# A change to a kernel

A Trainium2 kernel in raw Bass. Each change is traced through the code before it is run; then its result is given, and at the end why.

## The inputs

From the reference program:

~~~python
D_MODEL = 1024
BATCH = 1
SEQ = 512
DEPTH = 2
N_META = 16
NORM_EPS = 1e-6
SSM_D_INNER = 2 * D_MODEL
SSM_HEAD_DIM = 64
SSM_HEADS = SSM_D_INNER // SSM_HEAD_DIM
SSM_GROUPS = 4
SSM_HEADS_PER_GROUP = SSM_HEADS // SSM_GROUPS
SSM_STATE = 128
SSM_CONV = 4
SSM_CHUNK = 256
SSM_CONV_DIM = SSM_D_INNER + 2 * SSM_GROUPS * SSM_STATE
SSM_IN_DIM = SSM_D_INNER + SSM_CONV_DIM + SSM_HEADS
SB_HEAD_DIM = 64
SB_HEADS = D_MODEL // SB_HEAD_DIM
SB_WIDTH = SB_HEADS * SB_HEAD_DIM
SB_Q_BLOCK = 128
D_FF = 256 * ((8 * D_MODEL // 3 + 255) // 256)
FFN_CONV = 3
CHUNK = 64
LEFT_CHUNKS = 8
BAND = LEFT_CHUNKS + 1
ATTN_HEAD_DIM = 64
ATTN_HEADS = D_MODEL // ATTN_HEAD_DIM
MAX_REL = 256
DN_HEAD_DIM = 128
DN_HEADS = D_MODEL // DN_HEAD_DIM
DN_WIDTH = DN_HEADS * DN_HEAD_DIM
CONV_K = 4
D_FF_2 = 4 * D_MODEL
EPS = 1e-6
N_MIXERS = 2
N_ATTN_LAYERS = (DEPTH + 1) // 2
N_DN_LAYERS = DEPTH // 2
_drawn_inputs = setup_inputs
def setup_inputs(seed=0):
    out = dict(first_inputs(seed))
    for name, value in second_inputs(seed + 1).items():
        if name != "x":
            out[name + "_2"] = value
    return out
def setup_inputs(seed=0):
    import zlib
    import numpy as np
    out = dict(_drawn_inputs(seed))
    spreads = {}
    factors = {'kv_norm': 4.79,
     'sb_norm': 8.0,
     'ffn_norm': 2.884,
     'ffn_conv_b': 2.796,
     'attn_norm_2': 8.0,
     'attn_rel_bias_2': 4.111,
     'dn_norm_2': 3.619,
     'dn_head_norm_2': 6.276,
     'mlp_norm_2': 3.118,
     'final_norm_2': 2.872}
    for name, (base, spread) in spreads.items():
        noise = np.random.default_rng([zlib.crc32(name.encode()), seed]).standard_normal(out[name].shape)
        drawn = base * np.exp(spread * noise) if base else spread * noise
        out[name] = jnp.asarray(drawn.astype(out[name].dtype))
    for name, factor in factors.items():
        out[name] = (out[name] * factor).astype(out[name].dtype)
    return out
~~~

## The kernel

This version passes the check below. Parts that the changes do not touch are left out, as marked.

~~~python
from contextlib import ExitStack
import concourse.bass as bass
from concourse import mybir
F32 = mybir.dt.float32
F32R = mybir.dt.float32r
ACT = mybir.ActivationFunctionType
ALU = mybir.AluOpType
AX = mybir.AxisListType.X
P = 128
D = 1024
KT = D // P
META = 16
SEQ = 512
LA = META + SEQ
EPS = 1e-6
SSM_IN = 2048
# ... lines 17 to 54 left out
SLAB0, TILE0, TILES, KGS = {}, {}, {}, {}
_s = _t = 0
for _name, _tiles, _kgs in STAGES:
    SLAB0[_name], TILE0[_name], TILES[_name], KGS[_name] = _s, _t, _tiles, _kgs
# ... lines 59 to 63 left out
CONV0 = {"ffn0": 96, "ffn1": 96 + 132, "dn_in": 96 + 264}
MID0 = {"ffn0": 0, "ffn1": FT, "mlp0": 2 * FT, "mlp1": 2 * FT + MT}
LBLK = [(128 * i, min(P, LA - 128 * i), LA - 128 * i) for i in range(5)]
# ... lines 67 to 73 left out
def build_program(nc, slabs, params, x_in, rel_in, consts_in, out):
    ctx = ExitStack()
    with ctx:
        sems = {}
        def S(name):
            if name not in sems:
                sems[name] = ctx.enter_context(nc.semaphore(name))
            return sems[name]
# ... lines 82 to 101 left out
        X, X0 = place("mix_x", [P, 16, LA])
        B, B0 = place("mix_b", [P, 5, D])
# ... lines 104 to 107 left out
        v_tmp = sb("v_tmp", KT, LA, at=M0)
# ... lines 109 to 124 left out
        cacc, CACC_AT = place("conv_acc", [P, 2, LA])
# ... lines 126 to 145 left out
        def ps_tile(slot, T):
            return ps[:, 2 * slot:2 * slot + 2, 0:T // 2] if T > SEQ else ps[:, 2 * slot, 0:SEQ]
        def halves(T):
            return ((0, T // 2), (T // 2, T // 2)) if T > SEQ else ((0, SEQ),)
        def cut(ap, T):
            return ap.rearrange("p (a b) -> p a b", a=2) if T > SEQ else ap
        def hv(kt, T):
            return h[:, kt, LA - T:LA]
# ... lines 154 to 156 left out
            return S("tile_taken"), 2 + TILE0[NORM_AFTER[n]] + kt + 1
        def slab_hi(act, s, i=0):
            n = s + AHEAD
            act.wait_ge(S(f"w_loaded{n % RING}"), 16 * (n // RING + 1) + 16 * i)
            act.activation(w_high[:, n % RING, :], w_raw[:, n % RING, :], ACT.Copy).then_inc(S("w_hi"), 1)
        def slab_lo(dve, s, i=0):
            n = s + AHEAD
            dve.wait_ge(S("w_hi"), n + 1 + 4 * i)
            dve.tensor_tensor(w_low[:, n % RING, :], w_raw[:, n % RING, :],
                              w_high[:, n % RING, :].bitcast(F32), ALU.subtract).then_inc(S("w_lo"), 1)
        def lows_begin(eng, name):
            eng.wait_ge(S("w_lo"), SLAB0[name] + AHEAD)
        def lows_pool(pool, name):
            lows_begin(pool, name)
            steps(pool, name, lambda j, i: slab_lo(pool, SLAB0[name] + j, i))
# ... lines 172 to 180 left out
        def gemm(pe, name, hi, lo, T, blocks=KT, ready=None, between=None, norm=None):
            s0, t0, kgs = SLAB0[name], TILE0[name], KGS[name]
            def body(j, i):
                slot, kg = (s0 + j) % RING, j % kgs
                tslot = (t0 + j // kgs) % 2
                pe.wait_ge(S("w_lo"), s0 + j + 1 + 4 * i)
                if kg == 0:
                    pe.wait_ge(S("tile_taken"), t0 + j // kgs + 1 + (4 // kgs) * i)
                for b in range(blocks):
                    kb = kg * KT + b
                    if ready is not None and j < kgs:
# ... lines 192 to 194 left out
                    end = kg == kgs - 1 and b == blocks - 1
# ... lines 196 to 198 left out
                mm.then_inc(S("slab_done"), 1)
            if norm is not None:
                n = TILES[name] * kgs
# ... lines 202 to 213 left out
            for j in range(TILES[name] * kgs):
                body(j, 0)
                between(j)
        def blocks_pe(pe, s, bank, hi, lo, b0, b1, k0, start, stop, T=LA):
# ... lines 218 to 226 left out
        def gemm_lead(pe, name, hi, lo, k, ready, T):
            s0, t0 = SLAB0[name], TILE0[name]
            def part(j, b0, b1):
                for b in range(b0, b1):
                    if j == 0:
                        pe.wait_ge(ready[0], ready[1] + b + 1)
                    mm = blocks_pe(pe, s0 + j, 2 * ((t0 + j) % 2), hi, lo, b, b + 1, b, b == 0, b == k - 1, T)
                return mm
            for j in range(2):
                pe.wait_ge(S("w_lo"), s0 + j + 1)
                pe.wait_ge(S("tile_taken"), t0 + j + 1)
                part(j, 0, k - 1)
            for j in range(2):
                part(j, k - 1, k).then_inc(S("slab_done"), 1)
            for j in range(2, KT):
                pe.wait_ge(S("w_lo"), s0 + j + 1)
                pe.wait_ge(S("tile_taken"), t0 + j + 1)
                part(j, 0, k).then_inc(S("slab_done"), 1)
        def taken(name, j, i, per=4):
            return 2 + TILE0[name] + j + 1 + per * i
        def take_scaled(dve, name, j, i, dst, T, scale=None):
            dve.wait_ge(S("slab_done"), SLAB0[name] + j + 1 + 4 * i)
            src = ps_tile((TILE0[name] + j) % 2, T)
            if scale is None:
                op = dve.tensor_tensor(cut(dst, T), src, cut(rstd[:, 0:T], T), ALU.mult)
            else:
                op = dve.scalar_tensor_tensor(cut(dst, T), src, scale, cut(rstd[:, 0:T], T), ALU.mult, ALU.mult)
            op.then_inc(S("tile_taken"), 1)
        def conv_taps(dve, name, j, i, width, wcol, conv0, T, skip=0):
            src, acc = pad[:, j % 2, :], cacc[:, j % 2, 0:T]
            off = 4 - width + skip
            dve.wait_ge(S("tile_taken"), taken(name, j, i))
            dve.tensor_scalar(acc, src[:, off:off + T], wcol(0), None, ALU.mult).then_inc(S("conv"), 1)
            for k in range(1, width):
                dve.wait_ge(S("conv"), conv0 + width * j + k + width * 4 * i)
                dve.scalar_tensor_tensor(acc, src[:, off + k:off + k + T], wcol(k), acc,
                                         ALU.mult, ALU.add).then_inc(S("conv"), 1)
# ... lines 264 to 267 left out
        def split_hi(act, n, xi, kt, gain, T, gk=0):
            sem, v = after_residual(n, kt)
            act.wait_ge(sem, v)
            act.activation(xh[:, kt, 0:T], hv(kt, T), ACT.Copy, scale=gain_col(gain, gk + kt))\
               .then_inc(S("x_hi"), 1)
        def split_lo(dve, xi, kt, gain, T, gk=0):
            dve.wait_ge(S("x_hi"), KT * xi + kt + 1)
            dve.scalar_tensor_tensor(xl[:, kt, 0:T], hv(kt, T), gain_col(gain, gk + kt),
                                     xh[:, kt, 0:T].bitcast(F32), ALU.mult, ALU.subtract).then_inc(S("x_lo"), 1)
        def residual_dve(dve, name, T, split=None, join=False):
            s0, kgs = SLAB0[name], KGS[name]
            for u in range(KT):
                for kg in range(kgs):
                    s = s0 + u * kgs + kg
                    if s + AHEAD < N_SLABS:
                        slab_lo(dve, s)
                dve.wait_ge(S("slab_done"), s0 + (u + 1) * kgs)
                dve.tensor_tensor(cut(hv(u, T), T), ps_tile((TILE0[name] + u) % 2, T), cut(hv(u, T), T),
                                  ALU.add).then_inc(S("tile_taken"), 1)
                if split and u >= 1:
                    split_lo(dve, split[0], u - 1, split[1], SEQ if join else T, split[2])
                    if join and u >= 2:
                        join_add(dve, u - 1)
            if split:
                split_lo(dve, split[0], KT - 1, split[1], SEQ if join else T, split[2])
            if join:
                join_add(dve, KT - 1)
        def join_square(act, u):
            if u >= 3:
                act.wait_ge(S("join_sum"), u - 2)
            dst = t1[:, 0, 0:SEQ] if u == 0 else cacc[:, u % 2, 0:SEQ]
            act.activation(dst, hv(u, SEQ), ACT.Square, scale=col("final_norm", u)).then_inc(S("join_sq"), 1)
        def join_add(dve, u):
# ... lines 301 to 303 left out
            dve.tensor_tensor(t1[:, 0, 0:SEQ], t1[:, 0, 0:SEQ], cacc[:, u % 2, 0:SEQ], ALU.add).then_inc(S("join_sum"), 1)
        def residual_act(act, name, T, n=None, split=None, join=False, first=0):
            s0, kgs = SLAB0[name], KGS[name]
            for u in range(KT):
                for kg in range(kgs):
                    s = s0 + u * kgs + kg
                    if s >= s0 + first and s + AHEAD < N_SLABS:
                        slab_hi(act, s)
# ... lines 312 to 317 left out
                elif n == 9:
# ... lines 319 to 324 left out
                    act.activation(hv(u, T), hv(u, T), ACT.Copy, scale=col("final_norm_2", u)).then_inc(S("y_gain"), 1)
        def square_of(kt):
            return sqa if kt == 0 else (sqb, rvar)[kt % 2]
        def square(act, n, kt, T):
            if kt == 0:
                act.wait_ge(S("stat_ready"), stat_no(n))
# ... lines 331 to 333 left out
            act.activation(square_of(kt)[:, 0:T], hv(kt, T), ACT.Square).then_inc(S("squares"), 1)
        def stats_pool(pool, n, T):
            for kt in range(1, KT if n < 9 else KT - 1):
# ... lines 337 to 339 left out
                pool.tensor_tensor(sqa[:, 0:T], sqa[:, 0:T], square_of(kt)[:, 0:T], ALU.add).then_inc(S("sumsq"), 1)
        def stats_pe(pe, n, T):
# ... lines 342 to 349 left out
            mm.then_inc(S("stat_ready"), 1)
        def stats_act(act, n, T):
            if n < 9:
                act.preload_act_table_set("natural_log_exp_and_others")
            act.wait_ge(S("stat_ready"), stat_no(n) + 1)
            act.activation(cut(rvar[:, 0:T], T), ps_tile(2, T), ACT.Ln, scale=1.0 / D, bias=eps_col[:])\
# ... lines 356 to 370 left out
        def ffn_dve(dve, layer, n, split):
# ... lines 372 to 375 left out
            for r, k in enumerate(FFN_ROUNDS):
                name = f"ffn{layer}_up{r}"
                conv0 = CONV0[f"ffn{layer}"] + 6 * pair
                mid0 = MID0[f"ffn{layer}"] + pair
                g0 = layer * FT + pair
                def hid_lo(q, i):
                    dve.wait_ge(S("mid_hi"), mid0 + q + 1 + 2 * i)
                    dve.tensor_tensor(tile_of(ml, q + 2 * i, TD), t1[:, q, 0:TD], tile_of(mh, q + 2 * i, TD).bitcast(F32),
                                      ALU.subtract).then_inc(S("mid_lo"), 1)
                def body(j, i):
# ... lines 386 to 388 left out
                    if r:
                        slab_lo(dve, SLAB0[name] + j, i)
# ... lines 391 to 393 left out
                    if j % 2:
                        dve.wait_ge(S("conv"), conv0 + 3 * (j + 1) + 12 * i)
                        dve.wait_ge(S("gate"), g0 + q + 1 + 2 * i)
                        dve.scalar_tensor_tensor(t1[:, q, 0:TD], cacc[:, 1, 0:TD], rcol("ffn_conv_b", tile, 4 * i),
                                                 t2[:, q, 0:TD], ALU.add, ALU.mult).then_inc(S("hidden"), 1)
# ... lines 399 to 405 left out
        def ffn_act(act, layer, n, n_next, split):
# ... lines 407 to 410 left out
            for r, k in enumerate(FFN_ROUNDS):
# ... lines 412 to 416 left out
                def body(j, i):
# ... lines 418 to 420 left out
                    if j % 2 == 0:
                        act.wait_ge(S("conv"), conv0 + 3 * (j + 1) + 12 * i)
                        act.activation(t2[:, q, 0:TD], cacc[:, 0, 0:TD], ACT.Silu,
                                       bias=rcol("ffn_conv_b", tile, 4 * i)).then_inc(S("gate"), 1)
                    else:
                        act.wait_ge(S("hidden"), g0 + q + 1 + 2 * i)
                        act.activation(tile_of(mh, q + 2 * i, TD), t1[:, q, 0:TD], ACT.Copy).then_inc(S("mid_hi"), 1)
# ... lines 428 to 435 left out
        def mlp_dve(dve, layer, n, split):
            stats_dve(dve, n)
            for r in range(MT // KT):
# ... lines 439 to 447 left out
                def body(j, i):
                    slab_lo(dve, SLAB0[name] + j, i)
                    dve.wait_ge(S("slab_done"), SLAB0[name] + j + 1 + 4 * i)
                    dve.scalar_tensor_tensor(t1[:, j % 2, 0:SEQ], ps_tile((TILE0[name] + j) % 2, SEQ), 0.0,
                                             rstd[:, 0:SEQ], ALU.max, ALU.mult).then_inc(S("tile_taken"), 1)
                    if j:
                        hid_lo(j - 1, i)
                    dve.wait_ge(S("tile_taken"), taken(name, j, i))
# ... lines 456 to 461 left out
        def mlp_act(act, layer, n, n_next, split):
            stats_act(act, n, SEQ)
            for r in range(MT // KT):
                name = f"mlp{layer}_up{r}"
                def body(j, i):
                    slab_hi(act, SLAB0[name] + j, i)
                    act.wait_ge(S("tile_taken"), taken(name, j, i))
                    act.activation(mh[:, bass.ds(j + 4 * i, 1), 0:SEQ].rearrange("p a t -> p (a t)"),
                                   t1[:, j % 2, 0:SEQ], ACT.Square).then_inc(S("mid_hi"), 1)
# ... lines 471 to 497 left out
        def scaled_stage_dve(dve, name, dst, T, scale=None):
# ... lines 499 to 504 left out
        def conv_stage_dve(dve, name, first, wname, conv0, T):
            def body(j, i):
                take_scaled(dve, name, j, i, pad[:, j % 2, 3:3 + T], T)
                dve.wait_ge(S("conv_used"), first + j + 1 + 4 * i)
                conv_taps(dve, name, j, i, 4, lambda t: rcol(wname, 4 * (first % 24 + j) + t, 16 * i), conv0, T)
            steps(dve, name, body)
        def conv_stage_act(act, name, first, bname, conv0, T, dst):
            def body(j, i):
                slab_hi(act, SLAB0[name] + j + 1, i)
                act.wait_ge(S("conv"), conv0 + 4 * (j + 1) + 16 * i)
                kw = {"bias": rcol(bname, first + j, 4 * i)} if bname else {}
                act.activation(dst(j + 4 * i), cacc[:, j % 2, 0:T], ACT.Silu, **kw).then_inc(S("conv_used"), 1)
            steps(act, name, body)
        def tile_of(t, k, T):
            return t[:, bass.ds(k, 1), 0:T].rearrange("p a t -> p (a t)")
        def vtok_pe(pe, src, T, sem, base, first, bank=4):
# ... lines 521 to 530 left out
        def vtok_dve(dve, dst, T, first, bank=4):
# ... lines 532 to 579 left out
        def ssd_pe(pe):
# ... lines 581 to 583 left out
            def z_slab(j):
                pe.wait_ge(S("w_lo"), Z0 + j + 1)
                pe.wait_ge(S("tile_taken"), Z_T + j + 1)
                blocks_pe(pe, Z0 + j, 2 * ((Z_T + j) % 2), xh, xl, 0, KT, 0, True, True).then_inc(S("slab_done"), 1)
# ... lines 588 to 611 left out
            def cb_products(g, k, b0):
                for i, bk, c, t, m in CB_STEP[k]:
                    s0, n, _ = LBLK[i]
# ... lines 615 to 617 left out
            def x_transposes(g, k, b0):
                for a, i in enumerate(XT_STEP[k]):
                    s0, n, _ = LBLK[i]
# ... lines 621 to 641 left out
            def out_tile(w):
# ... lines 643 to 648 left out
                mm.then_inc(S("slab_done") if u % 2 else S("ssd_even"), 1)
# ... lines 650 to 656 left out
            pe.wait_ge(S("tile_taken"), tiles_out("z"))
# ... lines 658 to 674 left out
                    slot_taken = (S("tile_taken"), 2 + OUT_T + hh - FIRST_OUT + 1)
# ... lines 676 to 689 left out
            for w in range(SSM_HEADS - FIRST_OUT, 4 * KT):
                if w == SSM_HEADS - FIRST_OUT:
                    pe.wait_ge(S("ssd_y_taken"), SSM_HEADS // 2)
                else:
                    pe.wait_ge(S("tile_taken"), OUT_T + w + 1)
# ... lines 695 to 698 left out
        def ssd_act(act):
            for kt in range(KT):
# ... lines 701 to 703 left out
                act.activation(first_square(kt), h[:, kt, :], ACT.Square).then_inc(S("squares"), 1)
# ... lines 705 to 713 left out
            def z_gate(j):
                act.wait_ge(S("tile_taken"), taken("z", j, 0))
                act.activation(z_t[:, j, :], z_t[:, j, :], ACT.Silu).then_inc(S("z_silu"), 1)
# ... lines 717 to 737 left out
            def group_hi(g, f):
                t = 4 * g + f
                act.wait_ge(S("hg_full"), t + 1)
                act.activation(hg_hi[:, t, :], X[:, t, :], ACT.Copy).then_inc(S("hg_hi"), 1)
# ... lines 742 to 782 left out
        def ssd_dve(dve):
# ... lines 784 to 851 left out
            def gate_y(p):
# ... lines 853 to 855 left out
                dve.tensor_tensor(X[:, p, :], X[:, p, :], z_t[:, p, :], ALU.mult).then_inc(S("ssd_gated"), 1)
# ... lines 857 to 866 left out
            def add_out(w):
                if w % 2:
                    dve.wait_ge(S("slab_done"), OUT_S + w // 2 + 1)
# ... lines 870 to 872 left out
                dve.tensor_tensor(cut(h[:, u, :], LA), ps[:, b:b + 2, 0:264], cut(h[:, u, :], LA),
                                  ALU.add).then_inc(S("tile_taken"), 1)
# ... lines 875 to 932 left out
        def ssd_pool(pool):
            for kt in range(1, KT):
# ... lines 935 to 937 left out
                pool.tensor_tensor(sqa[:], sqa[:], first_square(kt), ALU.add).then_inc(S("sumsq"), 1)
# ... lines 939 to 942 left out
            for g in range(GROUPS):
                acc = gsq[g % 2]
                for f in range(4):
                    t = 4 * g + f
                    pool.wait_ge(S("ssd_gated"), t + 1)
                    if f == 0:
                        if g >= 2:
                            pool.wait_ge(S("ssd_gsum"), g - 1)
                        pool.tensor_tensor(acc[:], X[:, t, :], X[:, t, :], ALU.mult).then_inc(S("ssd_gsq"), 1)
# ... lines 952 to 954 left out
                    pool.tensor_tensor(sqb[:], X[:, t, :], X[:, t, :], ALU.mult).then_inc(S("ssd_gsq"), 1)
                    pool.wait_ge(S("ssd_gsq"), c + 1)
                    pool.tensor_tensor(acc[:], acc[:], sqb[:], ALU.add).then_inc(S("ssd_gsq"), 1)
# ... lines 958 to 988 left out
        def sb_pe(pe):
            gemm(pe, "k", xh, xl, LA, ready=(S("x_lo"), 16), norm=2)
            def v_half(f, half, bank):
                s = SV + 2 * f
                if half == 0:
                    pe.wait_ge(S("w_lo"), s + 1)
                    pe.wait_ge(S("tile_taken"), v_tile(f) + (1 if f == 0 else 2))
                mm = blocks_pe(pe, s, bank, xh, xl, 4 * half, 4 * half + 4, 4 * half, half == 0, half == 1)
                if half:
                    mm.then_inc(S("slab_done"), 1)
            def q_half(f, half, bank):
                s = SV + 2 * f + 1
                if half == 0:
                    pe.wait_ge(S("w_lo"), s + 1)
                    pe.wait_ge(S("tile_taken"), q_tile(f) + (1 if f < 2 else 2))
                    pe.wait_ge(S("x_lo"), 32)
                mm = blocks_pe(pe, s, bank, mh, ml, 4 * half, 4 * half + 4, 4 * half, half == 0, half == 1)
                if half:
                    mm.then_inc(S("slab_done"), 1)
            def v_transposes(f):
                pe.wait_ge(S("tile_taken"), 2 + v_tile(f) + 1)
# ... lines 1010 to 1012 left out
            def logits(hh):
                f, po, b0 = hh // 2, 64 * (hh % 2), sb_base(hh)
                pe.wait_ge(S("tile_taken"), 2 + max(q_tile(f), q_tile(1), vt_tile(1)) + 1)
                if hh >= 2:
                    pe.wait_ge(S("sb_o"), hh - 1)
                for i in (1, 0, 2, 3, 4):
                    s0, n, _ = LBLK[i]
# ... lines 1020 to 1040 left out
            def values(hh):
                po, b0 = 64 * (hh % 2), sb_base(hh)
                pe.wait_ge(S("sb_min"), 3 * hh + 3)
                for k, (blocks, _, _, _) in enumerate(SB_PARTS):
                    pe.wait_ge(S("sb_w"), 3 * hh + k + 1)
                    for i in blocks:
                        s0, n, _ = LBLK[i]
# ... lines 1048 to 1054 left out
            def out_tile(r, u, bank, all_taken):
# ... lines 1056 to 1058 left out
                pe.wait_ge(S("tile_taken"), t + (2 if all_taken else 1))
                mm = blocks_pe(pe, s, bank, o_hi[:, :, LA - LT_IN:LA], o_lo[:, :, LA - LT_IN:LA], 4 * (u % 2), 4 * (u % 2) + 4,
                               4 * r, True, True, LT_IN)
                mm.then_inc(S("slab_done") if u % 2 else S("sb_even"), 1)
# ... lines 1063 to 1087 left out
        def sb_act(act):
            stats_act(act, 2, LA)
            for j in range(KT):
                slab_hi(act, SLAB0["k"] + j)
                if j == 0:
                    act.wait_ge(S("slab_done"), SLAB0["k"])
# ... lines 1094 to 1141 left out
        def sb_dve(dve):
# ... lines 1143 to 1149 left out
            def take_v(f, bank):
                dve.wait_ge(S("slab_done"), SV + 2 * f + 1)
                dve.tensor_tensor(cut(X[:, 15, :], LA), ps[:, bank:bank + 2, 0:264], cut(rstd[:], LA), ALU.mult)\
                   .then_inc(S("tile_taken"), 1)
            def take_q(f, bank):
                dve.wait_ge(S("slab_done"), SV + 2 * f + 2)
                dve.scalar_tensor_tensor(cut(X[:, 8 + f, :], LA), ps[:, bank:bank + 2, 0:264], 0.125, cut(rstd[:], LA),
                                         ALU.mult, ALU.mult).then_inc(S("tile_taken"), 1)
            def take_vt(f):
# ... lines 1159 to 1161 left out
                dve.tensor_copy(B[0:META, 4, P * f:P * f + P], ps[0:META, b + 1, 0:P]).then_inc(S("tile_taken"), 1)
# ... lines 1163 to 1186 left out
            def add_out(r, u, bank):
                s, t = SLAB0[f"sb_out{r}"] + u // 2, TILE0[f"sb_out{r}"] + u
                if u % 2:
                    dve.wait_ge(S("slab_done"), s + 1)
                else:
                    dve.wait_ge(S("sb_even"), 4 * r + u // 2 + 1)
                dve.tensor_tensor(cut(hv(u, LT_IN), LT_IN), ps[:, bank:bank + 2, 0:LT_IN // 2], cut(hv(u, LT_IN), LT_IN),
                                  ALU.add).then_inc(S("tile_taken"), 1)
# ... lines 1195 to 1225 left out
        def sb_pool(pool):
# ... lines 1227 to 1235 left out
            def running_sums(hh):
                if hh:
                    pool.wait_ge(S("sb_sums"), 3 * hh)
                for k, (blocks, _, _, _) in enumerate(SB_PARTS):
# ... lines 1240 to 1246 left out
                    for i in blocks:
                        if i in run_t:
# ... lines 1249 to 1255 left out
                            pool.tensor_tensor(sums[:, P:nl], own[:, P:nl], earlier, ALU.add).then_inc(S("sb_run"), 1)
# ... lines 1257 to 1262 left out
        def join_pe(pe):
# ... lines 1264 to 1266 left out
            pe.matmul(ps[:, 5, :], ones[:, 0:P], t1[:, 0, 0:SEQ], start=True, stop=True).then_inc(S("stat_ready"), 1)
        def join_dve(dve):
            v = rvar[:, 0:SEQ]
            dve.wait_ge(S("stat_ready"), 5)
            dve.tensor_scalar(v, ps[:, 4, :], EPS / D, EPS * EPS, ALU.mult, ALU.add).then_inc(S("join_var"), 1)
            dve.wait_ge(S("join_var"), 1)
            dve.scalar_tensor_tensor(v, ps[:, 5, :], 1.0 / D, v, ALU.mult, ALU.add).then_inc(S("join_var"), 1)
# ... lines 1274 to 1316 left out
        def rel_pe(pe):
            def unit(n, half):
                s = SR + n
                if half == 0:
                    pe.wait_ge(S("w_lo"), s + 1)
                    pe.wait_ge(S("tile_taken"), TR0 + n + (1 if n <= AHEAD_UNITS else 2))
                mm = blocks_pe(pe, s, unit_bank(n), xh, xl, 4 * half, 4 * half + 4, 4 * half, half == 0, half == 1, SEQ)
                if half:
                    mm.then_inc(S("slab_done"), 1)
            def v_transposes(f):
                pe.wait_ge(S("tile_taken"), TR0 + 3 * f + 2 + 3)
# ... lines 1328 to 1330 left out
            def scores(hh):
                f, po = hh // 2, 64 * (hh % 2)
                if hh % 2 == 0:
                    pe.wait_ge(S("tile_taken"), TR0 + 3 * f + 2 + 2)
# ... lines 1335 to 1354 left out
            def values(hh):
# ... lines 1356 to 1358 left out
                else:
                    pe.wait_ge(S("tile_taken"), TR0 + AHEAD_UNITS + 2)
# ... lines 1361 to 1367 left out
            def out_tile(r, u):
# ... lines 1369 to 1373 left out
                pe.wait_ge(S("tile_taken"), t + (2 if r == 0 and u < 5 else 1))
                mm = blocks_pe(pe, s, out_bank(r, u), mh, ml, 4 * (u % 2), 4 * (u % 2) + 4, 4 * r, True, True, SEQ)
                mm.then_inc(S("slab_done") if u % 2 else S("rel_even"), 1)
            pe.wait_ge(S("w_lo"), SR + 1)
            pe.wait_ge(S("tile_taken"), TR0 + 2)
# ... lines 1379 to 1381 left out
            mm.then_inc(S("slab_done"), 1)
# ... lines 1383 to 1441 left out
        def rel_dve(dve):
            slab_lo(dve, SR)
            join_dve(dve)
            def take_unit(n):
                f, kind = n // 3, n % 3
                dve.wait_ge(S("slab_done"), SR + n + 1)
# ... lines 1448 to 1456 left out
                op.then_inc(S("tile_taken"), 1)
# ... lines 1458 to 1461 left out
            def maxima(hh):
# ... lines 1463 to 1465 left out
                for k, i in enumerate(S_ORDER):
                    n, (bk, c) = P * (i + 1), S_AT[i]
                    dve.wait_ge(S("rel_scores"), 3 * hh + max(k, 1))
                    dve.tensor_tensor_reduce(prob[:, hh % 2, POFF[i]:POFF[i] + n], ps[:, bk, c:c + n],
                                             rel_t[:, hh % 2, 384 - P * i:SEQ], 1.0, -BIG, ALU.add, ALU.max,
# ... lines 1471 to 1495 left out
            def add_out(r, u):
                bank = out_bank(r, u)
                if u % 2:
                    dve.wait_ge(S("slab_done"), SLAB0[f"rel_out{r}"] + u // 2 + 1)
# ... lines 1500 to 1502 left out
                dve.tensor_tensor(hv(u, SEQ), ps[:, bank, :], hv(u, SEQ), ALU.add).then_inc(S("tile_taken"), 1)
# ... lines 1504 to 1509 left out
            for n in range(AHEAD_UNITS):
                if n:
                    slab_lo(dve, SR + n)
# ... lines 1513 to 1519 left out
            for hh in range(NH):
# ... lines 1521 to 1526 left out
                slab_lo(dve, begun[0])
                take_slot(3 * hh)
                take_t(hh)
                if len(begun) > 1:
                    slab_lo(dve, begun[1])
# ... lines 1532 to 1536 left out
            for u in range(KT):
                if u % 2 == 0:
                    slab_lo(dve, SLAB0["rel_out1"] + u // 2)
# ... lines 1540 to 1551 left out
        DH = 8
# ... lines 1553 to 1572 left out
        buf = [big[0:9], big[9:18]]
        R8, RB = slice(0, DH), slice(32, 32 + DH)
        osq = [sqa, rstd]
        l2_buf = [sqa[:, 0:SEQ], t1[:, 0, 0:SEQ], t1[:, 1, 0:SEQ], t2[:, 0, 0:SEQ], t2[:, 1, 0:SEQ],
                  big[16][:].rearrange("p a b -> p (a b)"), big[17][:].rearrange("p a b -> p (a b)"),
                  cacc[:, 0, 0:SEQ], cacc[:, 1, 0:SEQ], pad[:, 0, 3:3 + SEQ]]
        NL2 = len(l2_buf)
        L2_AFTER = {0: (0, 1, 2), 1: (3,), 2: (4, 5, 6, 7), 3: (8, 9), 4: (10, 11, 12), 5: (13, 14, 15)}
        K_BANKS = ((1, 2), (4, 1), (6, 1), (1, 2))
        def l2_tile(u):
            return (u + 8) % 16
        row_buf = [B[R8, k, 0:SEQ] for k in range(5)]
        ab_t, g_rows = sqb, rvar
        def kc(hh, c):
            return X[:, 8 + hh, P * c:P * c + P]
        def bcast4(m):
            return m.rearrange("p (o n) -> p o n", o=1).to_broadcast((P, CH, P))
        def dn_pe(pe):
            gemm(pe, "ab", xh, xl, SEQ, ready=(S("x_lo"), KT * 7), norm=7)
            for name in ("dn_qk", "dn_v"):
                gemm(pe, name, xh, xl, SEQ)
            def to_tokens(src, i, bank, step):
# ... lines 1595 to 1597 left out
            def after_z(j):
                for u in L2_AFTER.get(j, ()):
                    pe.wait_ge(S("l2_sq"), u + 1)
                    if u >= 4:
                        pe.wait_ge(S("l2_ln"), u - 3)
                    pe.matmul(ps[:, 4 + u % 4, :], ones[:, 0:P], l2_buf[u % NL2], start=True, stop=True).then_inc(S("l2_sum"), 1)
                if 1 <= j <= 4:
                    if j == 1:
                        pe.wait_ge(S("conv_used"), 2 + 48)
                    else:
                        pe.wait_ge(S("vtok_taken"), j - 1)
                    to_tokens(lambda f: v_tmp[:, f, :], j - 1, 1, 2)
                elif j == 5:
# ... lines 1611 to 1613 left out
                    for c in range(CH):
                        pe.transpose(ps[:, 1, 8 * c:8 * c + 8], g_rows[R8, P * c:P * c + P], ident[R8, R8])
# ... lines 1616 to 1618 left out
                elif j == 6:
                    pe.wait_ge(S("dn_tok"), 2)
                    pe.wait_ge(S("l2_done"), 8)
                    to_tokens(lambda f: X[:, 8 + f, :], 0, *K_BANKS[0])
                elif j == 7:
                    pe.wait_ge(S("l2_ln"), 16)
                    for i in (1, 3, 2):
                        if i == 3:
                            pe.wait_ge(S("k_tokens"), 1)
                        to_tokens(lambda f: X[:, 8 + f, :], i, *K_BANKS[i])
            gemm(pe, "dn_z", xh, xl, SEQ, between=after_z)
            pe.wait_ge(S("tile_taken"), tiles_out("dn_z"))
            pe.wait_ge(S("l2_done"), 16)
# ... lines 1632 to 1638 left out
            for pr in range(DH // 2):
                both = [(z, 2 * pr + z, 4 * z, buf[z]) for z in range(2)]
                for z, hh, b0, w in both:
                    if pr:
                        pe.wait_ge(S("dn_vnew"), 8 * (pr - 1) + 6 + z + 1)
                    elif z:
                        pe.wait_ge(S("vtok_taken"), 6)
                    pe.matmul(ps[:, b0, :], ident[R8, hh:hh + 1].to_broadcast((DH, P)), g_rows[R8, 0:SEQ],
# ... lines 1647 to 1649 left out
                for z, hh, b0, w in both:
# ... lines 1651 to 1656 left out
                    for c in range(CH):
                        mm = pe.matmul(ps[:, b0 + 3, P * c:P * c + P], kc(hh, c), X[:, hh, P * c:P * c + P],
# ... lines 1659 to 1705 left out
                        pe.matmul(ps[:, b0 + 3, 0:P], w[KD][:, c, :], vnew[z][:], start=True, stop=True).then_inc(S("dn_sp"), 1)
            out_sums(DH // 2 - 1)
            pe.wait_ge(S("dn_oln"), DH)
            pe.wait_ge(S("dn_o"), 1)
            gemm(pe, "dn_out", mh, ml, SEQ, ready=(S("dn_o"), 0))
        def dn_act(act):
            stats_act(act, 7, SEQ)
# ... lines 1713 to 1719 stand in the diff
                    act.activation(l2_buf[u % NL2], ps[:, 4 + u % 4, :], ACT.Ln, bias=eps_col[:]).then_inc(S("l2_ln"), 1)
                for u in range(4 * g, 4 * g + 4):
                    act.wait_ge(S("l2_ln"), u + 1)
                    act.activation(l2_buf[u % NL2], l2_buf[u % NL2], ACT.Exp, scale=-0.5).then_inc(S("l2_r"), 1)
            sem = S("dn_softplus")
# ... lines 1725 to 1730 stand in the diff
                    act.activation(dneg[R8, :], col("dn_a_log_2", 0, R8), ACT.Exp).then_inc(sem, 1)
                    act.activation(ab_t[RB, 0:SEQ], ab_t[RB, 0:SEQ], ACT.Sigmoid).then_inc(sem, 1)
                elif j in (2, 3, 5, 6):
# ... lines 1734 to 1739 stand in the diff
            def z_gates():
                for j in range(KT):
                    act.wait_ge(S("tile_taken"), taken("dn_z", j, 0))
                    act.activation(zd_t[:, j, 0:SEQ], zd_t[:, j, 0:SEQ], ACT.Silu).then_inc(S("dn_z_silu"), 1)
                act.preload_act_table_set("natural_log_exp_and_others")
            act.wait_ge(S("slab_done"), SLAB0["dn_out"])
            for i, n in ((0, 5), (3, 7)):
# ... lines 1747 to 1750 left out
            def out_squares(pr):
                for z in range(2):
                    act.wait_ge(S("dn_sp"), 8 * pr + 6 + z + 1)
                    act.activation(osq[z][:, 0:SEQ], ps[:, 4 * z + 2, :], ACT.Square).then_inc(S("dn_osq"), 1)
# ... lines 1755 to 1767 left out
            for pr in range(DH // 2):
# ... lines 1769 to 1789 left out
                for k in range(1, 7):
# ... lines 1791 to 1796 left out
                    if k in (2, 3):
                        for c in range(CH):
                            op = act.activation(buf[z][BV][:, c, :], B[:, c, P * (2 * pr + z):P * (2 * pr + z) + P], ACT.Copy,
                                                scale=be_tok[:, c, 2 * pr + z:2 * pr + z + 1])
                        op.then_inc(S("dn_bv"), 1)
                    elif k in (4, 5):
# ... lines 1803 to 1816 left out
        def dn_dve(dve):
            stats_dve(dve, 7)
            dve.memset(pad[:, :, 0:3], 0.0)
            slab_lo(dve, SLAB0["ab"])
            dve.wait_ge(S("stat_ready"), 7)
            dve.wait_ge(S("sumsq"), 7 * 7)
            take_scaled(dve, "ab", 0, 0, ab_t[:, 0:SEQ], SEQ)
            conv_stage_dve(dve, "dn_qk", 24, "dn_conv_w_2", CONV0["dn_in"], SEQ)
            conv_stage_dve(dve, "dn_v", 40, "dn_conv_w_2", CONV0["dn_in"] + 64, SEQ)
            sem = S("dn_rows")
            def decay_rows():
                softplus_dve(dve, sem, 0, S("dn_softplus"), 3, ab_t[R8, 0:SEQ], col("dn_dt_bias_2", 0, R8), *row_buf)
                dve.wait_ge(S("dn_softplus"), 4)
                dve.tensor_scalar(dneg[R8, :], dneg[R8, :], -1.0, None, ALU.mult).then_inc(sem, 1)
                dve.wait_ge(sem, 10)
                dve.tensor_scalar(row_buf[3], row_buf[4], dneg[R8, :], None, ALU.mult).then_inc(sem, 1)
                dve.wait_ge(sem, 11)
                for c in range(CH):
                    dve.tensor_tensor_scan(g_rows[R8, P * c:P * c + P], ones[R8, 0:P], row_buf[3][:, P * c:P * c + P], 0.0,
                                           ALU.mult, ALU.add).then_inc(S("dn_scan"), 1)
            def l2_apply(g):
                for u in range(4 * g, 4 * g + 4):
                    t = l2_tile(u)
                    dve.wait_ge(S("l2_r"), u + 1)
                    dve.scalar_tensor_tensor(X[:, t, 0:SEQ], X[:, t, 0:SEQ], P ** -0.5 if t < 8 else 1.0,
                                             l2_buf[u % NL2], ALU.mult, ALU.mult).then_inc(S("l2_done"), 1)
            def take_tokens(dst, i, n, bank, step):
                dve.wait_ge(S("vtok_ready"), n + 1)
                dve.tensor_copy(dst[:, i, 0:SEQ], ps[:, bank, :])
                dve.tensor_copy(dst[:, i, SEQ:2 * SEQ], ps[:, bank + step, :]).then_inc(S("vtok_taken"), 1)
            lows_begin(dve, "dn_z")
            for j in range(KT):
                take_scaled(dve, "dn_z", j, 0, zd_t[:, j, 0:SEQ], SEQ)
                if j == 7:
                    dve.wait_ge(S("slab_done"), SLAB0["dn_out"])
# ... lines 1852 to 1862 stand in the diff
                if j in (3, 4):
                    l2_apply(j - 3)
                elif j == 6:
                    l2_apply(2)
                    l2_apply(3)
            dve.wait_ge(S("dn_softplus"), 6)
            dve.wait_ge(S("dn_tok"), 2)
# ... lines 1870 to 1873 left out
            def norm_out(hh):
                o, g = v_tmp[:, hh, 0:SEQ], zd_t[:, hh, 0:SEQ]
# ... lines 1876 to 1889 left out
            for pr in range(DH // 2):
                both = [(z, 2 * pr + z, 4 * z, buf[z]) for z in range(2)]
                for z, hh, b0, w in both:
                    dve.wait_ge(S("dn_bc"), hh + 1)
                    dve.tensor_tensor(w[KB][:].rearrange("p a b -> p (a b)"), X[:, 8 + hh, 0:SEQ], ps[:, b0 + 1, :],
# ... lines 1895 to 1916 left out
                def queries(z, hh, b0, w):
                    dve.wait_ge(S("dn_egc"), hh + 1)
                    q = w[QG][:].rearrange("p a b -> p (a b)")
                    dve.tensor_tensor(q, q, X[:, hh, 0:SEQ], ALU.mult)
                for k in range(1, 7):
# ... lines 1922 to 1931 left out
                    elif k in (3, 4) and pr:
                        norm_out(2 * pr - 5 + k)
                    elif k == 5 and pr:
                        out_lo(pr - 1)
                for c in range(CH):
                    if c:
                        for z, hh, b0, w in both:
                            dve.wait_ge(S("dn_ks"), 6 * pr + 2 * (c - 1) + z + 1)
                            dve.scalar_tensor_tensor(resid[z][:], ps[:, b0, 0:P], nbe_tok[:, c, hh:hh + 1], w[BV][:, c, :],
                                                     ALU.mult, ALU.add).then_inc(S("dn_resid"), 1)
# ... lines 1942 to 1944 left out
                    for z, hh, b0, w in both:
                        dve.wait_ge(S("dn_sp"), 8 * pr + 2 * c + z + 1)
                        if c:
                            dve.wait_ge(S("dn_state"), 8 * pr + 2 * (c - 1) + z + 1)
                            op = dve.scalar_tensor_tensor(state[z][:], state[z][:], eglast[z][:, c:c + 1], ps[:, b0 + 3, 0:P],
                                                          ALU.mult, ALU.add)
                        else:
                            op = dve.tensor_copy(state[z][:], ps[:, b0 + 3, 0:P])
                        op.then_inc(S("dn_state"), 1)
                for z, hh, b0, w in both:
                    dve.wait_ge(S("dn_osq"), hh + 1)
                    dve.tensor_copy(v_tmp[:, hh, 0:SEQ], ps[:, b0 + 2, :]).then_inc(S("dn_oraw"), 1)
            norm_out(DH - 2)
            norm_out(DH - 1)
            out_lo(DH // 2 - 1)
# ... lines 1960 to 1980 stand in the diff
                    pool.wait_ge(S("dn_edm"), hh + 1)
                    pool.affine_select(out=w[DM][:], in_=w[DM][:], compare_op=ALU.is_ge, fill=0.0, base=0,
                                       pattern=[[0, CH], [1, P]], channel_multiplier=-1).then_inc(S("dn_mask"), 1)
                for k in range(1, 7):
                    for z, hh, b0, w in both:
                        pool.wait_ge(S("dn_pw"), 14 * pr + 2 * (k - 1) + z + 1)
                        if k == 1:
# ... lines 1988 to 1990 left out
        def ffn_parts(layer, n, xi, n_next, split):
            def pool(e):
                lows_pool(e, f"ffn{layer}_up0")
# ... lines 1994 to 2006 left out
        def finish(eng, tiles, sem):
            eng.wait_ge(S("rstd_ready"), stat_no(9) + 1)
            eng.wait_ge(S("y_gain"), KT)
            for kt in tiles:
                eng.tensor_tensor(hv(kt, SEQ), hv(kt, SEQ), rstd[:, 0:SEQ], ALU.mult).then_inc(sem, 1)
# ... lines 2012 to 2026 left out
        def _(sp):
# ... lines 2028 to 2036 left out
            with sp.Fori(1, N_SLABS // RING) as i:
                for j in range(RING):
                    sp.wait_ge(S("slab_done"), 4 * i + (j + 1 - RING))
                    sp.dma_start(w_raw[:, j, :], slabs[bass.ds(4 * i + j, 1)].rearrange("a p n -> (a p) n"))\
                      .then_inc(S(f"w_loaded{j}"), 16)
            for n in range(N_SLABS // RING * RING, N_SLABS):
                sp.wait_ge(S("slab_done"), n - RING + 1)
                sp.dma_start(w_raw[:, n % RING, :], slabs[n]).then_inc(S(f"w_loaded{n % RING}"), 16)
            for kt in (0, 5, 1, 2, 6, 3, 7, 4):
# ... lines 2046 to 2049 left out
                sp.dma_start(out[:, kt, :], hv(kt, SEQ)).then_inc(S("out_stored"), 16)
# ... lines 2051 to 2056 left out
        def _(act):
            act.sem_inc(S("conv_used"), 2)
            act.preload_act_table_set("natural_log_exp_and_others")
            slab_hi(act, -AHEAD)
# ... lines 2061 to 2064 left out
        def _(dve):
            dve.sem_inc(S("tile_taken"), 2)
            dve.memset(eps_col[:], EPS)
            dve.memset(pad[:, :, 0:3], 0.0).then_inc(S("pad_zero"), 1)
            slab_lo(dve, -AHEAD)
# ... lines 2070 to 2093 left out
def host_arrays(np, a):
# ... lines 2095 to 2124 left out
    conv = np.concatenate([a["ssd_conv_w"][0][:, SSM_IN:], a["ssd_conv_w"][0][:, :SSM_IN]], axis=1).T
# ... lines 2126 to 2167 left out
~~~

## The check

Each version is built for the chip and then run in the instruction-level simulator with its race detector on. The run must end, and the outputs must be finite and agree with the reference within bounds. A version can fail by a data race, a semaphore race, a deadlock, NaN or inf, wrong values, a read of memory that it has not written, or a refusal by the build. The simulator fills memory that was never written with NaN and refuses most reads of bytes that still belong to an earlier tile. The race detector takes semaphore waits and drains, with what follows from them, as order. Queue order serves between TensorE's matmuls and transposes, except in the row-tile case below; on another engine it does not order a compute instruction's write after an earlier compute instruction's read, whatever the distance. It also counts as data races, when nothing orders them, two engines on one PSUM bank and 32-partition quadrant, reads included; two matmuls from different row tiles of one tiling mode into one bank and quadrant; and two Pool instructions in which different Q7 cores both read or both write the same 16 partitions, the cores being counted from each operand's start partition. A wait on an engine's compute instruction covers its earlier compute instructions. Most reads of SBUF or PSUM bytes last written under another tensor's name are refused, padding included.

## Change 1, to the kernel above

~~~diff
--- before.py
+++ after.py
@@ -1713,7 +1713,20 @@
             slabs_act(act, "ab")
             slab_hi(act, SLAB0["dn_qk"])
             conv_stage_act(act, "dn_qk", 24, None, CONV0["dn_in"], SEQ, lambda k: tile_of(X, k, SEQ))
-            conv_stage_act(act, "dn_v", 40, None, CONV0["dn_in"] + 64, SEQ, lambda k: tile_of(v_tmp, k, SEQ))
+            def l2_square(u):
+                if u == 0:
+                    act.wait_ge(S("conv_used"), 2 + 24 + 16)
+                    act.wait_ge(S("stat_ready"), 7)
+                if u >= NL2:
+                    act.wait_ge(S("l2_done"), u - NL2 + 1)
+                act.activation(l2_buf[u % NL2], X[:, l2_tile(u), 0:SEQ], ACT.Square).then_inc(S("l2_sq"), 1)
+            for j in range(KT):
+                slab_hi(act, SLAB0["dn_v"] + j + 1)
+                act.wait_ge(S("conv"), CONV0["dn_in"] + 64 + 4 * (j + 1))
+                act.activation(v_tmp[:, j, 0:SEQ], cacc[:, j % 2, 0:SEQ], ACT.Silu).then_inc(S("conv_used"), 1)
+                if j < 7:
+                    l2_square(j)
+            act.wait_ge(S("conv_used"), 2 + 48)
             def l2_factors(g):
                 for u in range(4 * g, 4 * g + 4):
                     act.wait_ge(S("l2_sum"), u + 1)
@@ -1725,6 +1738,8 @@
             for j in range(KT):
                 if j:
                     slab_hi(act, SLAB0["dn_z"] + j)
+                for u in {0: (7, 8, 9), 4: (10, 11, 12, 13)}.get(j, ()):
+                    l2_square(u)
                 if j == 0:
                     act.preload_act_table_set("natural_log_exp_and_others")
                     softplus_act(act, sem, 0, ab_t[R8, 0:SEQ], col("dn_dt_bias_2", 0, R8), row_buf[0], row_buf[1])
@@ -1734,6 +1749,9 @@
                     if j == 2:
                         act.preload_act_table_set("natural_log_exp_and_others")
                     l2_factors((2, 3, 5, 6).index(j))
+                    if j == 5:
+                        l2_square(14)
+                        l2_square(15)
             act.wait_ge(S("dn_tok"), 1)
             act.activation(nbe_tok[:].rearrange("p a b -> p (a b)"), gc_tok[:].rearrange("p a b -> p (a b)"),
                            ACT.Exp).then_inc(sem, 1)
@@ -1852,11 +1870,11 @@
                     take_tokens(k_tok, 1, 5, *K_BANKS[1])
                     take_tokens(k_tok, 2, 7, *K_BANKS[2])
                 slab_lo(dve, SLAB0["dn_z"] + j)
+                if 1 <= j <= 4:
+                    take_tokens(B, j - 1, j - 1, 1, 2)
                 if j == 1:
                     decay_rows()
-                if 1 <= j <= 4:
-                    take_tokens(B, j - 1, j - 1, 1, 2)
-                elif j == 5:
+                if j == 5:
                     dve.wait_ge(S("dn_rows_t"), 1)
                     dve.tensor_copy(gc_tok[:].rearrange("p a b -> p (a b)"), ps[:, 1, 0:32]).then_inc(S("dn_tok"), 1)
                     dve.tensor_copy(be_tok[:].rearrange("p a b -> p (a b)"), ps[:, 3, 0:32]).then_inc(S("dn_tok"), 1)
@@ -1960,21 +1978,7 @@
             residual_dve(dve, "dn_out", SEQ, (8, "mlp_norm_2", KT))
         def dn_pool(pool):
             lows_pool(pool, "dn_qk")
-            lows_begin(pool, "dn_v")
-            for j in range(2):
-                slab_lo(pool, SLAB0["dn_v"] + j)
-            for u in range(16):
-                if u == 0:
-                    pool.wait_ge(S("conv_used"), 2 + 24 + 16)
-                    pool.wait_ge(S("stat_ready"), 7)
-                if u == 7:
-                    pool.wait_ge(S("conv_used"), 2 + 48)
-                if u >= NL2:
-                    pool.wait_ge(S("l2_done"), u - NL2 + 1)
-                pool.tensor_tensor(l2_buf[u % NL2], X[:, l2_tile(u), 0:SEQ], X[:, l2_tile(u), 0:SEQ], ALU.mult)\
-                    .then_inc(S("l2_sq"), 1)
-                if u < 6:
-                    slab_lo(pool, SLAB0["dn_v"] + 2 + u)
+            lows_pool(pool, "dn_v")
             for pr in range(DH // 2):
                 both = [(z, 2 * pr + z, 4 * z, buf[z]) for z in range(2)]
                 for z, hh, b0, w in both:
~~~

### Trace

1. The diff, hunk by hunk.
   - dn_act, dn_v: `conv_stage_act` becomes a Python loop of 8. `l2_square(0..6)` on ScalarE is interleaved, then a wait for `conv_used` 50. It writes `l2_buf` slots 0 to 6 and increments `l2_sq`.
   - dn_act, dn_z: squares 7, 8, 9 at j=0 (cacc[0], cacc[1], pad[0]) and 10 to 13 at j=4 (slots 0 to 3).
   - dn_act, dn_z: squares 14 and 15 (slots 4 and 5) at j=5, after `l2_factors(2)`.
   - dn_dve: at j=1, `take_tokens(B, 0, 0, 1, 2)` moves in front of `decay_rows()`. `if j == 5` replaces the elif.
   - dn_pool: the squares and their waits go. `lows_pool(pool, "dn_v")` does the low halves.

2. The ScalarE dn_v loop. It waits for `CONV0["dn_in"] + 64 + 4 * (j + 1)`: +4 at j=0, +32 at j=7. The old body gave the same values with `16 * i`. `slab_hi(act, SLAB0["dn_v"] + j + 1)` covers dn_v+1 up to dn_z+0, and dn_z's own loop starts with `if j:`. The destination `v_tmp[:, j, 0:SEQ]` equals `tile_of(v_tmp, j, SEQ)`. The counts agree.

3. Squares 0 to 6. Do they read X before it is written? u=0 reads X tile 8 and u=6 reads tile 14. The wait for 2+24+16 = 42 covers all sixteen dn_qk Silu writes. sqa (slot 0) was last read by the norm-7 statistics matmul, and `act.wait_ge(S("stat_ready"), 7)` orders that. For t1 and t2, the `conv` wait on VectorE covers VectorE's earlier reads and what those had waited for. The overlay of `big` is not printed. The removed Pool block obtained its order from ScalarE's own `conv_used` and from `stat_ready`, both of which ScalarE now waits on.

4. Squares 7 to 9. cacc was read by ScalarE's own Silu calls, and a queue does not order the later write. `act.wait_ge(S("conv_used"), 2 + 48)` does. VectorE's taps on pad and cacc end with the `conv` value +32, already waited for at j=7.

5. Squares 10 to 15: can the queue stall for ever?
   - u=10..13 at ScalarE j=4 wait for `l2_done` 1..4, which come from `l2_apply(0)` at VectorE j=3. That needs `l2_r` 4 (ScalarE j=2) and `vtok_ready` 3 (TensorE `after_z(3)`). TensorE there needs `l2_sq` 10 (given at j=0) and `l2_ln` 6 (factors(1) at ScalarE j=3). All precede j=4.
   - `after_z(4)`, u=12, waits for `l2_sq` 13 (j=4) and `l2_ln` 9. The latter is the first Ln of factors(2) at j=5, which needs only `l2_sum` 9 from `after_z(3)`.
   - u=14 and 15 wait for `l2_done` 5 and 6 from `l2_apply(1)` at VectorE j=4. That needs `vtok_ready` 4, given after u=12 above.
   - `after_z(5)`, u=15, needs `l2_sq` 16 and `l2_ln` 12, both from j=5.

   No cycle. Slot reuse is also ordered, since `l2_done` u-9 is VectorE's read of that slot.

6. Pool. `lows_pool` waits for `w_lo` to reach SLAB0["dn_v"]+AHEAD and then makes 8 low halves. The removed waits were `conv_used` 42 and 50, `stat_ready` 7 and `l2_done` up to 6. The next printed Pool access is the mask after `dn_edm`; that semaphore's producer is not printed. Pool no longer squares into `l2_buf`, so those removed waits guard no squares of its own there.

7. The VectorE reorder. Do the two swapped calls share bytes? `row_buf = [B[R8, k, 0:SEQ] for k in range(5)]`, so `row_buf[0]` is B partitions 0 to 7, block 0, columns 0 to 511. `take_tokens(B, 0, ...)` runs `dve.tensor_copy(dst[:, i, 0:SEQ], ps[:, bank, :])` with i=0, writing B block 0, columns 0 to 511, on all partitions. The bytes overlap completely.

8. What `row_buf[0]` holds then. At ScalarE j=0, `softplus_act(act, sem, 0, ab_t[...], ..., row_buf[0], row_buf[1])` uses it. At VectorE j=1, `decay_rows` passes `*row_buf` to `softplus_dve`, waiting for `dn_softplus` 3. Formerly the row work finished (waits on `dn_rows` 10 and 11) before tokens landed in block 0. Now the tokens land first: partitions 0 to 7 of `row_buf[0]` carry v tokens when `softplus_dve` starts.

9. Is it a race with ScalarE? Before the copy, VectorE runs `slab_lo(dve, SLAB0["dn_z"] + 1)`, which waits for the `w_hi` of ScalarE's `slab_hi` at j=1. That is queued behind the j=0 softplus, and a wait on an engine's compute instruction covers its earlier compute instructions. The overwrite is therefore ordered after ScalarE's writes, and it happens on every schedule.

10. Is it a race within VectorE? The copy of columns 0 to 511 carries no increment that `decay_rows` waits for. A first `softplus_dve` instruction touching `row_buf[0]` would follow with only the second `tensor_copy` between. The Trainium skill reports that one intervening Vector instruction removed the stale read it measured. Later instructions appear chained through `dn_rows`: nine counts come from `softplus_dve`, because the tenth is awaited after `dneg`. The body of `softplus_dve` is left out, so which instruction touches the row first is open.

11. Consequence. If `softplus_dve` reads `row_buf[0]`, softplus may be built from v tokens, and `row_buf[3]`, the scan and `g_rows` may be wrong for all 8 heads. If it writes that row as scratch, the v tokens of the first 8 positions in the first 512 columns are destroyed, and `buf[z][BV]` scales them from B. Handing it all five rows makes at least one of these the expected case. Blocks 1 to 3 are filled at j=2 to 4, after `decay_rows`, and are unharmed.

12. Weighing. The moved squares close on `conv_used`, `stat_ready` and `l2_done`, without a cycle. The swapped VectorE calls collide in B block 0 on every schedule, in an order the waits enforce. That points to finite but wrong decays or v tokens. Less likely are a same-engine race report, or an overflow where a wrong decay is exponentiated. The forecast is wrong values.

Verdict before the run: it gives wrong values (chance of passing: 4 in 100).

### Result

The version failed with a data race.

~~~text
RaceCondition: Single-core race (core 0)
READ(mix_b_58) without proper synchronization with prior op WRITE(mix_b_58) which is DVE instruction #2059, but this READ is only synchronized with DVE instructions through #2054.
Prior Instruction I-9396 : DVE TensorCopy wait:S[vtok_ready]>=1 out=[dt.float32@mix_b_58_set:[[5120, 128], [1, 512]]] in=[dt.float32@ps_set+512:[[4096, 128], [1, 512]]] 
Current Instruction I-9399 : DVE TensorScalarPtr wait:S[dn_softplus]>=3 out=[dt.float32@mix_b_58_set+2048:[[5120, 8], [1, 512]]] in=[dt.float32@mix_b_58_set:[[5120, 8], [1, 512]], 1, -1] op0=AluOpType.add reverse0=False op1=AluOpType.add reverse1=False apply_transpose=False is_tensor_scalar_addr=False is_scalar_tensor_tensor=False is_tensor_tensor_scan=False negate_second_output=False  update:S[dn_rows]++1
~~~

## Trying a fix

Steps 7 and 10 found it: I-9396 (DVE #2059, `vtok_ready` 1) is the token copy, and I-9399 reads `row_buf[0]` after `dn_softplus` 3, synchronized only through #2054. A wait would leave tokens as softplus input, so `decay_rows()` must come first; the swap alone is undone.

~~~diff
--- before.py
+++ after.py
@@ -1871,9 +1871,9 @@
                     take_tokens(k_tok, 2, 7, *K_BANKS[2])
                 slab_lo(dve, SLAB0["dn_z"] + j)
+                if j == 1:
+                    decay_rows()
                 if 1 <= j <= 4:
                     take_tokens(B, j - 1, j - 1, 1, 2)
-                if j == 1:
-                    decay_rows()
-                if j == 5:
+                elif j == 5:
                     dve.wait_ge(S("dn_rows_t"), 1)
                     dve.tensor_copy(gc_tok[:].rearrange("p a b -> p (a b)"), ps[:, 1, 0:32]).then_inc(S("dn_tok"), 1)
~~~

`decay_rows()` again consumes the rows before tokens land in B block 0, as in the passing kernel, so the reported read no longer follows that copy. No count changes. The remaining risk is the squares' move to ScalarE, unproved beyond this message: a hidden race on an `l2_buf` slot, perhaps in the overlay of `big`, or a stall on `l2_done` at ScalarE j=4 and 5. Step 5 finds no cycle there, so a pass is likely. Chance of passing: 87 in 100.

The patched version passed the check.

The run confirms that the old order of the two calls closes the race, with the moved squares on ScalarE kept; nothing ran on a chip. The patch cures the fault and gives up the early emptying of PSUM banks 1 and 3. The try's "`decay_rows()` must come first" holds only while `row_buf[0]` lies in B block 0: redefining `row_buf` over blocks 1 to 3, filled from j=2 on, could be another mend. "Steps 7 and 10 found it" overstates step 10, which left it open.

## Why change 1 failed

The check's rule decides: on VectorE only waits and drains order a read after a write. The first token copy has no `then_inc`, and no wait before the read covers it. Before the change `decay_rows()`, with its `dn_rows` waits, came first.

On a chip (not run) the tokens would overwrite `row_buf[0]`, which `softplus_dve` still has to read, and with at least the second `tensor_copy` between, that read would most likely get tokens.

The trace in hindsight. Steps 7 to 9 found the swapped calls, the shared bytes and the forced overwrite. Step 10 leaned on the wrong evidence: "The Trainium skill reports that one intervening Vector instruction removed the stale read it measured." That is a measurement on the chip; the check accepts only waits and drains. Step 10 also left the matter open because `softplus_dve` is not printed, and step 12 ranked the race "Less likely". Step 12's "in an order the waits enforce" is false of the two VectorE calls: the waits order ScalarE's softplus before the copy, but no wait orders the copy before VectorE's read. Step 8's "carry v tokens when `softplus_dve` starts" takes the same missing order for granted.

The printed lines made the race the likelier end, though they could not settle it. `softplus_dve` is handed all five rows, ScalarE's softplus uses `row_buf[0]`, and a first VectorE touch, read or write, needs a wait or a drain that covers the copy. Step 9 itself places the ScalarE work before the copy, so `dn_softplus` 3 cannot cover it. Only a wait or a drain inside the unprinted body could have, and the message shows that none did before the read.

The message settles the first of step 11's alternatives: the row is read. The race is raised at the read, before any output is compared. The patched version has neither the race nor the read of tokens, since `decay_rows()` comes before the tokens. The counts in step 5 stand.

To carry over. When two calls on VectorE are swapped and their buffers alias, find the wait or drain that orders the first call's access before the second call's conflicting one, and ask whether the second call may see the new bytes at all; a neighbouring instruction or a wait on another engine's earlier work does not count in this check.
